# Merging the split-precision Q and K projection matmuls over a joint view of the activation halves, with two-step evacuation on the scalar and vector engines

A Trainium2 kernel in raw Bass, reviewed for correctness before it was run.

## The reference

~~~python
import jax, jax.numpy as jnp
from jax import lax
import numpy as np
D_MODEL = 1024
BATCH = 1
SEQ = 256
DEPTH = 2
CHUNK = 64
N_MIXERS = 2
POOL_WINDOWS = (2, 4, 8, 16)
N_POOL_GROUPS = len(POOL_WINDOWS)
POOL_GROUP_DIM = D_MODEL // N_POOL_GROUPS
HEAD_DIM = 64
N_HEADS = D_MODEL // HEAD_DIM
Q_BLOCK = 128
D_FF_DENSE = ((8 * D_MODEL // 3 + 127) // 128) * 128
N_EXPERTS = 8
TOP_K = 2
D_FF_EXPERT = 7 * D_MODEL // 2
RMS_EPS = 1e-6
N_POOL_LAYERS = (DEPTH + 1) // 2
N_ATTN_LAYERS = DEPTH // 2
N_DENSE_LAYERS = (DEPTH + 1) // 2
N_MOE_LAYERS = DEPTH // 2
NEG_INF = -1e30
kernel_name = "hybrid_pool_fox_moe_trunk"
def rms_norm(x, g):
    xf = x.astype(jnp.float32)
    y = xf * lax.rsqrt(jnp.mean(xf * xf, axis=-1, keepdims=True) + RMS_EPS)
    return (y * g.astype(jnp.float32)).astype(x.dtype)
def pool_mixer(h, w_group, scale):
    B, S, D = h.shape
    hf = h.astype(jnp.float32)
    cum = jnp.cumsum(hf, axis=1)
    t = jnp.arange(S)
    outs = []
    for g, w in enumerate(POOL_WINDOWS):
        sl = slice(g * POOL_GROUP_DIM, (g + 1) * POOL_GROUP_DIM)
        c = cum[:, :, sl]
        c_lag = jnp.pad(c, ((0, 0), (w, 0), (0, 0)))[:, :S]
        count = jnp.minimum(t + 1, w).astype(jnp.float32)
        mean = (c - c_lag) / count[None, :, None]
        outs.append(mean - hf[:, :, sl])
    pooled = jnp.stack(outs, axis=2).astype(h.dtype)
    mixed = jnp.einsum('bsgc,gcd->bsgd', pooled, w_group).reshape(B, S, D)
    return mixed * scale
def forgetting_attention(h, w_in, b_f, w_out):
    B, S, D = h.shape
    proj = h @ w_in
    q, k, v, f_logit = jnp.split(proj, [D, 2 * D, 3 * D], axis=-1)
    q = q.reshape(B, S, N_HEADS, HEAD_DIM)
    k = k.reshape(B, S, N_HEADS, HEAD_DIM)
    v = v.reshape(B, S, N_HEADS, HEAD_DIM)
    log_f = jax.nn.log_sigmoid((f_logit + b_f).astype(jnp.float32))
    c = jnp.cumsum(log_f, axis=1).transpose(0, 2, 1)
    n_blk = S // Q_BLOCK
    q_blocks = q.reshape(B, n_blk, Q_BLOCK, N_HEADS, HEAD_DIM).transpose(1, 0, 3, 2, 4)
    c_blocks = c.reshape(B, N_HEADS, n_blk, Q_BLOCK).transpose(2, 0, 1, 3)
    pos_k = jnp.arange(S)
    scale = HEAD_DIM ** -0.5
    def one_block(args):
        q_i, c_i, i = args
        pos_q = i * Q_BLOCK + jnp.arange(Q_BLOCK)
        logits = jnp.einsum('bhqd,bshd->bhqs', q_i, k).astype(jnp.float32) * scale
        logits = logits + c_i[..., :, None] - c[:, :, None, :]
        mask = pos_q[:, None] >= pos_k[None, :]
        logits = jnp.where(mask[None, None], logits, NEG_INF)
        p = jax.nn.softmax(logits, axis=-1).astype(v.dtype)
        return jnp.einsum('bhqs,bshd->bqhd', p, v)
    o = lax.map(one_block, (q_blocks, c_blocks, jnp.arange(n_blk)))
    o = o.transpose(1, 0, 2, 3, 4).reshape(B, S, D)
    return o @ w_out
def swiglu(h, w_gate, w_up, w_down):
    return (jax.nn.silu(h @ w_gate) * (h @ w_up)) @ w_down
def moe_swiglu(h, w_router, w_gate, w_up, w_down):
    logits = (h @ w_router).astype(jnp.float32)
    top_val, top_idx = lax.top_k(logits, TOP_K)
    top_w = jax.nn.softmax(top_val, axis=-1)
    gates = jnp.sum(jax.nn.one_hot(top_idx, N_EXPERTS, dtype=jnp.float32) * top_w[..., None], axis=-2)
    gates = gates.astype(h.dtype)
    out = jnp.zeros_like(h)
    for e in range(N_EXPERTS):
        out = out + gates[..., e:e + 1] * swiglu(h, w_gate[e], w_up[e], w_down[e])
    return out
def setup_inputs(seed: int = 0) -> dict:
    key = jax.random.key(seed)
    ks = jax.random.split(key, 16)
    D, H = D_MODEL, N_HEADS
    def nrm(k, shape, fan_in):
        return jax.random.normal(k, shape, jnp.float32) * (fan_in ** -0.5)
    x = jax.random.normal(ks[0], (BATCH, SEQ, D), jnp.float32)
    norm_g = 1.0 + 0.05 * jax.random.normal(ks[1], (DEPTH, 4, D), jnp.float32)
    pool_w = nrm(ks[2], (N_POOL_LAYERS, N_POOL_GROUPS, POOL_GROUP_DIM, POOL_GROUP_DIM), POOL_GROUP_DIM)
    pool_scale = 1.0 + 0.1 * jax.random.normal(ks[3], (N_POOL_LAYERS, D), jnp.float32)
    attn_w_in = nrm(ks[4], (N_ATTN_LAYERS, D, 3 * D + H), D)
    attn_b_f = 3.0 + 0.5 * jax.random.normal(ks[5], (N_ATTN_LAYERS, H), jnp.float32)
    attn_w_out = nrm(ks[6], (N_ATTN_LAYERS, D, D), D)
    ffn_w_gate = nrm(ks[7], (N_DENSE_LAYERS, D, D_FF_DENSE), D)
    ffn_w_up = nrm(ks[8], (N_DENSE_LAYERS, D, D_FF_DENSE), D)
    ffn_w_down = nrm(ks[9], (N_DENSE_LAYERS, D_FF_DENSE, D), D_FF_DENSE)
    moe_w_router = nrm(ks[10], (N_MOE_LAYERS, D, N_EXPERTS), D)
    moe_w_gate = nrm(ks[11], (N_MOE_LAYERS, N_EXPERTS, D, D_FF_EXPERT), D)
    moe_w_up = nrm(ks[12], (N_MOE_LAYERS, N_EXPERTS, D, D_FF_EXPERT), D)
    moe_w_down = nrm(ks[13], (N_MOE_LAYERS, N_EXPERTS, D_FF_EXPERT, D), D_FF_EXPERT)
    return {"x": x, "norm_g": norm_g, "pool_w": pool_w, "pool_scale": pool_scale,
            "attn_w_in": attn_w_in, "attn_b_f": attn_b_f, "attn_w_out": attn_w_out,
            "ffn_w_gate": ffn_w_gate, "ffn_w_up": ffn_w_up, "ffn_w_down": ffn_w_down,
            "moe_w_router": moe_w_router, "moe_w_gate": moe_w_gate,
            "moe_w_up": moe_w_up, "moe_w_down": moe_w_down}
def reference(x, norm_g, pool_w, pool_scale, attn_w_in, attn_b_f, attn_w_out,
              ffn_w_gate, ffn_w_up, ffn_w_down,
              moe_w_router, moe_w_gate, moe_w_up, moe_w_down):
    for i in range(DEPTH):
        slot = i // 2
        h = rms_norm(x, norm_g[i, 0])
        if i % N_MIXERS == 0:
            y = pool_mixer(h, pool_w[slot], pool_scale[slot])
        else:
            y = forgetting_attention(h, attn_w_in[slot], attn_b_f[slot], attn_w_out[slot])
        x = x + rms_norm(y, norm_g[i, 1])
        h = rms_norm(x, norm_g[i, 2])
        if i % 2 == 0:
            y = swiglu(h, ffn_w_gate[slot], ffn_w_up[slot], ffn_w_down[slot])
        else:
            y = moe_swiglu(h, moe_w_router[slot], moe_w_gate[slot], moe_w_up[slot], moe_w_down[slot])
        x = x + rms_norm(y, norm_g[i, 3])
    return x
_drawn_inputs = setup_inputs
def setup_inputs(seed=0):
    import zlib
    import numpy as np
    out = dict(_drawn_inputs(seed))
    spreads = {}
    factors = {}
    for name, (base, spread) in spreads.items():
        noise = np.random.default_rng([zlib.crc32(name.encode()), seed]).standard_normal(out[name].shape)
        drawn = base * np.exp(spread * noise) if base else spread * noise
        out[name] = __import__('jax').numpy.asarray(drawn.astype(out[name].dtype))
    for name, factor in factors.items():
        out[name] = (out[name] * factor).astype(out[name].dtype)
    return out
~~~

## The kernel before

This version passed the check below.

Parts that the change does not touch are left out, as marked.

~~~python
from contextlib import ExitStack, nullcontext
import numpy as np
import concourse.bass as bass
from concourse import mybir
P = 128
D = 1024
KB = D // P
T = 256
TB = T // P
HALF = 512
POOL_WINDOWS = (2, 4, 8, 16)
POOL_G = len(POOL_WINDOWS)
H = 16
HD = D // H
LO_ROW = 64
F_DENSE = 2816
FG = 256
N_FG = F_DENSE // FG
N_FS = 1 + (F_DENSE - FG) // HALF
LAST_FS = N_FS - 1
E = 8
F_EXP = 3584
N_EG = F_EXP // HALF
EPS = 1e-6
NEG_INF = -1e30
UNIT = 2048
RAW_SLOTS = 10
EXTRA_SLOTS = 5
SPLIT_SLOTS = 3
FFN_U0 = 1
V_U0 = FFN_U0 + 3 * N_FG
QK_U0 = V_U0 + 4
OUT_U0 = QK_U0 + H // 2
MOE_U0 = OUT_U0 + 4
ROUND_UNITS = 6 * N_EG
PAIRS = E // 2
X_PAIRS = 4
CAP = 128
CAP_B = 64
N_BG = 4
ELEMENTWISE = N_EG + N_BG
PAIR_UNITS = 2 * ROUND_UNITS
EXPERT_RING = [j % (RAW_SLOTS + EXTRA_SLOTS) for j in range(PAIR_UNITS)]
SELECT_STEPS = 11
AHEAD = 4
LAST_YG = 10
TABLE_STEPS = 13
FIRST_STEPS = TABLE_STEPS + 9
WHOLE_UNITS = 3
C_IDENT = 0
C_ONES = 128
C_TRIS = 256
C_MASK = 384
C_IOTA = 768
C_ALL = 896
WARM_START = (14, 3)
WARM = (8, 6, 4, 4, 3, 5)
# ... lines 58 to 89 left out
def trunk(nc, x_d, norm_g, pool_w, pool_scale, w_in, b_f, w_out, ffn_gate, ffn_up, ffn_down,
# ... lines 91 to 94 left out
    u32 = mybir.dt.uint32
    ALU = mybir.AluOpType
    ACT = mybir.ActivationFunctionType
    AX = mybir.AxisListType
    with ExitStack() as ctx:
        def sb(name, shape, dt=f32):
            return ctx.enter_context(nc.sbuf_tensor(name, shape, dt))
        def sem(name):
            return ctx.enter_context(nc.semaphore(name))
        with nc.sbuf_tensor("order", [P, 8], f32) as order, nc.sbuf_tensor("order_i", [P, 8], u32) as order_i:
            pass
        gain_t = sb("gain_t", [P, KB])
        gain_t0 = sb("gain_t0", [P, KB])
        sums = sb("sums", [P, 8, TB, 2])
        root_t = sb("root_t", [P, 8, TB])
        rstd = sb("rstd", [P, 8, TB])
        gain_t6 = sb("gain_t6", [P, KB])
        bf = sb("bf", [H, 1])
        with nc.sbuf_tensor("raw_lo", [P, RAW_SLOTS, UNIT], f32r) as raw_lo:
            pass
        raw = sb("raw", [P, RAW_SLOTS, UNIT])
        w_hi = sb("w_hi", [P, SPLIT_SLOTS, UNIT], f32r)
        x = sb("x", [P, TB, D])
        xn = sb("xn", [P, TB, D])
        with nc.sbuf_tensor("x_t", [P, KB, T], f32) as x_t:
            pass
        with nc.sbuf_tensor("h_e", [P, 2, KB, P], f32r) as h_e:
            pass
        h_hi = sb("h_hi", [P, KB, T], f32r)
        with nc.sbuf_tensor("raw_h", [P, UNIT], f32) as raw_h:
            pass
        with nc.sbuf_tensor("raw_h_lo", [P, UNIT], f32r) as raw_h_lo:
            pass
        with nc.sbuf_tensor("pool_y", [P, TB, D], f32) as pool_y:
            pass
        h_lo = sb("h_lo", [P, KB, T], f32r)
        with nc.sbuf_tensor("o_hi", [P, KB, T], f32r) as o_hi:
            pass
        y = sb("y", [P, TB, D])
        with nc.sbuf_tensor("gain", [P, 2, D], f32) as gain:
            pass
        h_b = sb("h_b", [P, KB, CAP_B])
        aT_b = sb("aT_b", [P, HALF])
        gain_last = sb("gain_last", [P, D])
        consts = sb("consts", [P, C_ALL])
        silu = sb("silu", [P, HALF])
        act = sb("act", [P, HALF])
        with nc.sbuf_tensor("aT_b2", [P, HALF], f32) as aT_b2:
            pass
        aT_hi = sb("aT_hi", [P, HALF], f32r)
        aT_lo = sb("aT_lo", [P, HALF], f32r)
        with nc.sbuf_tensor("small_w", [P, KB, H + E], f32) as small_w:
            pass
        ctab = sb("ctab", [P, 12, E])
        ahead = sb("ahead", [P, E, E])
# ... lines 150 to 152 left out
        with nc.sbuf_tensor("bands", [P, POOL_G, 3 * P], f32) as bands, \
                nc.sbuf_tensor("scale", [P, D], f32) as scale:
            pass
        with ExitStack() as attn:
            def sa(name, shape, dt=f32):
                return attn.enter_context(nc.sbuf_tensor(name, shape, dt))
            with nc.sbuf_tensor("w_hi_q", [P, UNIT], f32r) as w_hi_q:
                pass
            qk = sa("qk", [P, 2 * T])
            logit = sa("logit", [P, 2, 3 * P])
            pT = sa("pT", [P, 2, 3 * P])
# ... lines 164 to 172 left out
            with nc.sbuf_tensor("w_hi_h", [P, UNIT], f32r) as w_hi_h:
                pass
            head_row = sa("head_row", [LO_ROW + H, H, P], f32r)
            with nc.sbuf_tensor("silu_w", [P, HALF], f32) as silu_w, nc.sbuf_tensor("act_w", [P, HALF], f32) as act_w, \
                    nc.sbuf_tensor("aT_hi_w", [P, HALF], f32r) as aT_hi_w, \
                    nc.sbuf_tensor("aT_lo_w", [P, HALF], f32r) as aT_lo_w:
                pass
            with nc.sbuf_tensor("h_whole", [P, KB, T], f32) as h_whole:
                pass
            o_lo = sa("o_lo", [P, KB, T], f32r)
            with nc.sbuf_tensor("norm_rows", [KB, P], f32) as norm_rows, nc.sbuf_tensor("ident8", [KB, KB], f32) as ident8:
                pass
            with nc.sbuf_tensor("w_hi_v", [P, UNIT], f32r) as w_hi_v:
                pass
            v = sa("v", [P, TB, D])
            aT_hi_x = sa("aT_hi_x", [P, HALF], f32r)
# ... lines 189 to 213 left out
        with nc.sbuf_tensor("raw_extra_lo", [P, EXTRA_SLOTS - 1, UNIT], f32r) as raw_extra_lo:
            pass
        raw_extra = sb("raw_extra", [P, EXTRA_SLOTS - 1, UNIT])
        bank = [ctx.enter_context(nc.psum_tensor(f"bank{i}", [P, HALF], f32)) for i in range(8)]
# ... lines 218 to 252 left out
        mean_done = sem("mean_done")
        sqrt_done = sem("sqrt_done")
        gain_in = [sem("gain_in0"), sem("gain_in1")]
        out_in = sem("out_in")
        sq_done = sem("sq_done")
        dve = sem("dve")
        xn_done = sem("xn_done")
        tr_done = sem("tr_done")
        h_hi_done = sem("h_hi_done")
        h_lo_done = sem("h_lo_done")
        y0_psum = sem("y0_psum")
        y_done = sem("y_done")
        yg_done = sem("yg_done")
        x_done = sem("x_done")
        silu_done = sem("silu_done")
        act_done = sem("act_done")
        aT_psum = sem("aT_psum")
        aT_hi_done = sem("aT_hi_done")
        aT_lo_done = sem("aT_lo_done")
        small_hi = sem("small_hi")
        small_lo = sem("small_lo")
        f_psum = sem("f_psum")
        fz_done = sem("fz_done")
        fe_done = sem("fe_done")
        fl_done = sem("fl_done")
        ncT_done = sem("ncT_done")
        v_done = sem("v_done")
        q_done = sem("q_done")
        k_done = sem("k_done")
        s_psum = sem("s_psum")
        mx_done = sem("mx_done")
        exp_done = sem("exp_done")
        p_done = sem("p_done")
        pT_psum = sem("pT_psum")
        pT_done = sem("pT_done")
        o_psum = sem("o_psum")
        o_hi_done = sem("o_hi_done")
        o_lo_done = sem("o_lo_done")
        out_half = sem("out_half")
        x_front = sem("x_front")
        x_t_done = sem("x_t_done")
        lg_psum = sem("lg_psum")
        gap_done = sem("gap_done")
        gexp_done = sem("gexp_done")
        m_done = sem("m_done")
        rank_psum = sem("rank_psum")
        rtab_done = sem("rtab_done")
        pairs_done = sem("pairs_done")
        gates_done = sem("gates_done")
        rank_copied = sem("rank_copied")
        sel_done = sem("sel_done")
        gT_psum = sem("gT_psum")
        gT_done = sem("gT_done")
        he_psum = sem("he_psum")
        he_hi_done = sem("he_hi_done")
# ... lines 308 to 317 left out
        for u in range(MOE_U0):
            on_slot[u % RAW_SLOTS] += 32 if QK_U0 <= u < OUT_U0 else 16
            landed.append(on_slot[u % RAW_SLOTS])
        def moe_slot(j):
# ... lines 322 to 358 left out
        def hi_place(u):
            if u >= QK_U0:
                return u % SPLIT_SLOTS
            return (1, 3, 5, 4, 2, 0)[(u + 2) % 6]
# ... lines 363 to 423 left out
        def _(sp):
# ... lines 425 to 435 left out
            load(0, pool_w[0].rearrange("g (b p) n -> p (g b) n", p=P), FG)
            sp.dma_start(scale[:, :], pool_scale.to_broadcast([P, D])).then_inc(scale_in, 16)
            sp.dma_start(gain[:, 1, :], norm_g[0, 1:2, :].to_broadcast([P, D])).then_inc(pool_gain_in, 16)
            sp.dma_start(consts[:, :], consts_d).then_inc(consts_in, 16)
# ... lines 440 to 532 left out
        def _(sc):
            def split_hi(to, source, arrived, used):
                sc.wait_ge(raw_in[source], arrived)
                if used is not None:
                    sc.wait_ge(unit_used, used)
                nc.scalar.activation(to, raw_slot(source), ACT.Copy).then_inc(hi_ready, 1)
            def hi(u):
                split_hi(hi_slot(u), slot_of(u), landed[u], hi_free(u))
            def squares(n, tb):
# ... lines 542 to 561 left out
            def input_hi(phase, blocks=range(TB)):
                for b in [2 * tb + i for tb in blocks for i in range(2)]:
                    sc.wait_ge(tr_done, 4 * phase + b + 1)
                    nc.scalar.activation(input_part(h_hi, phase, b), bank_blocks(phase, b),
                                         ACT.Copy).then_inc(h_hi_done, 1)
            def gained(k, columns, tb):
                return nc.scalar.activation(h_whole[:, k, tb * P:(tb + 1) * P], columns, ACT.Copy, scale=gain_t[:, k:k + 1])
# ... lines 569 to 573 left out
            def dense_hi(tb):
# ... lines 575 to 577 left out
                tok = slice(tb * P, (tb + 1) * P)
                nc.scalar.activation(h_hi[:, :, tok], h_whole[:, :, tok], ACT.Copy).then_inc(h_hi_done, 1)
            sc.dma_start(norm_rows[:, :], norm_g[0, 0, :].rearrange("(k p) -> k p", p=P)).then_inc(row_in, 16)
            sc.dma_start(ident8[:, :], consts_d[0:KB, C_IDENT:C_IDENT + KB]).then_inc(row_in, 16)
# ... lines 582 to 586 left out
            for half in range(2):
                cols = slice(half * HALF, (half + 1) * HALF)
                nc.scalar.activation(xn[:, 0, cols], x[:, 0, cols], ACT.Copy, scale=rstd[:, 0, 0:1]).then_inc(xn_half, 1)
            sc.wait_ge(x_in[1], 16)
            squares(0, 1)
            pooled_squares(0)
            sc.wait_ge(gain_t0_done, 1)
            for b in (2, 3):
                sc.wait_ge(tr_done, b + 1)
                for i in range(4):
                    k = 4 * (b - 2) + i
                    step = nc.scalar.activation(h_whole[:, k, P:T], bank[b][:, i * P:(i + 1) * P], ACT.Copy,
                                                scale=gain_t0[:, k:k + 1])
                step.then_inc(whole_act, 1)
            sc.wait_ge(gain_t_in, 16)
# ... lines 602 to 608 left out
            dense_hi(0)
            hi(WHOLE_UNITS)
            sc.wait_ge(tr_done, 4 + 2 + 1)
            for k in range(4):
# ... lines 613 to 617 left out
            squares(2, 1)
            hi(WHOLE_UNITS + 1)
            sc.wait_ge(small_in, 64)
            nc.scalar.activation(wf2[:, :, 0:H], small_w[:, :, 0:H], ACT.Copy).then_inc(small_hi, 1)
            def silu_dense(s, tb):
                if tb == 0:
# ... lines 624 to 626 left out
                if s == 0:
                    for t in range(TB):
                        cols = slice(t * FG, (t + 1) * FG)
                        step = nc.scalar.activation(silu[:, cols], bank[4][:, cols], ACT.Silu, scale=rstd[:, 2, t:t + 1])
                    step.then_inc(silu_done, 1)
                else:
                    nc.scalar.activation(silu_d[tb][:, :], bank[tb][:, :], ACT.Silu,
                                         scale=rstd[:, 2, tb:tb + 1]).then_inc(silu_done, 1)
            def aT_high(to, q):
                sc.wait_ge(aT_psum, q)
                nc.scalar.activation(to[:, :], bank[2][:, :], ACT.Copy).then_inc(aT_hi_done, 1)
            def aT_high_dense(s, tb):
                sc.wait_ge(aT_psum, at_f(s, tb))
# ... lines 640 to 642 left out
                elif s > 0:
                    sc.wait_ge(unit_used, u_down(s - 1) + units_f(s - 1))
                nc.scalar.activation(aT_dense(s, tb)[0][:, :], bank[2 + tb][:, :], ACT.Copy).then_inc(aT_hi_done, 1)
            split_dense = [WHOLE_UNITS + 2]
            def hi_upto(u):
                while split_dense[0] <= u:
                    hi(split_dense[0])
                    split_dense[0] += 1
            sc.wait_ge(rstd_done, 2)
# ... lines 652 to 671 left out
            input_hi(2, [0])
            post_squares(3, 1, ffn_out, (unit_used, V_U0), in_xn, after=5)
            squares(4, 1)
            hi_upto(QK_U0)
            input_hi(2, [1])
            sc.wait_ge(fz_done, 1)
            nc.scalar.activation(fe[:, :], fe[:, :], ACT.Exp, scale=-1.0).then_inc(fe_done, 1)
            sc.wait_ge(fe_done, 1)
            nc.scalar.activation(fl[:, :], fe[:, :], ACT.Ln, bias=1.0).then_inc(fl_done, 1)
            for half in range(2):
                sc.wait_ge(unit_used, V_U0 + half + 3)
                for tb in range(TB):
                    nc.scalar.activation(v[:, tb, half * HALF:(half + 1) * HALF], bank[4 + 2 * tb + half][:, :],
                                         ACT.Copy).then_inc(v_done, 1)
                if half == 0:
                    hi(QK_U0 + 1)
            def pT_copy(j):
                for i in range(2):
                    sc.wait_ge(pT_psum, 2 * j + i + 1)
                    if j > 0:
                        sc.wait_ge(o_psum, j)
                    nc.scalar.activation(pT[:, i, :], bank[4 + i][:, 0:3 * P], ACT.Copy).then_inc(pT_done, 1)
            def out_hi(j):
                sc.wait_ge(o_psum, j + 1)
                nc.scalar.activation(o_hi[:, j, :], bank[6][:, 0:T], ACT.Copy).then_inc(o_hi_done, 1)
            for j in range(H // 2):
                hi(QK_U0 + j + 2)
                sc.wait_ge(unit_used, QK_U0 + j + 1)
                if j > 0:
                    sc.wait_ge(s_psum, 2 * j)
                nc.scalar.activation(qk[:, 0:T], bank[0][:, 0:T], ACT.Copy, scale=HD ** -0.5).then_inc(q_done, 1)
                if j > 0:
                    pT_copy(j - 1)
                    out_hi(j - 1)
                for i in range(2):
                    for b in range(TB):
                        sc.wait_ge(mx_done, 2 * j + i + 1)
                        nc.scalar.activation(logit[:, i, b * P:(2 * b + 1) * P], logit[:, i, b * P:(2 * b + 1) * P],
                                             ACT.Exp, bias=nmx[:, j, 2 * i + b:2 * i + b + 1],
                                             accum_out=den[:, j, 2 * i + b:2 * i + b + 1]).then_inc(exp_done, 1)
            hi(OUT_U0 + 2)
            pT_copy(H // 2 - 1)
            out_hi(H // 2 - 1)
            hi(OUT_U0 + 3)
            def attn_out(tb, half):
                return bank[(3, 7, 1, 2)[2 * tb + half]][:, :]
            hi(MOE_U0)
            sc.wait_ge(eps_done, 1)
            nc.scalar.activation(root_t[:, 6, 1:2], root_t[:, 7, 0:1], ACT.Sqrt).then_inc(sqrt_done, 1)
            post_squares(5, 0, attn_out, (y0_psum, 3), in_xn, after=7)
            for half in range(2):
                sc.wait_ge(*((out_half, 1), (unit_used, MOE_U0))[half])
                nc.scalar.activation(in_xn(1, half), attn_out(1, half), ACT.Square,
                                     accum_out=sums[:, 5, 1, half:half + 1]).then_inc(sq_done, 1)
                if half == 0:
                    sc.wait_ge(sq_done, sq_at(5, 1) - 1)
                    nc.scalar.activation(root_t[:, 6, 0:1], sums[:, 5, 1, 0:1], ACT.Copy, scale=1.0 / D,
                                         bias=EPS).then_inc(mean_done, 1)
            sc.wait_ge(mean_done, 1)
            sc.wait_ge(sq_done, sq_at(5, 1))
            nc.scalar.activation(root_t[:, 5, 0:1], sums[:, 5, 1, 1:2], ACT.Sqrt, scale=1.0 / D,
                                 bias=root_t[:, 6, 0:1]).then_inc(sqrt_done, 1)
            def residual_copied(tb):
                for b in (2 * tb, 2 * tb + 1):
                    sc.wait_ge(tr_done, 4 * 3 + b + 1)
                    nc.scalar.activation(input_part(x_t, 3, b), bank_blocks(3, b), ACT.Copy).then_inc(x_t_done, 1)
            for tb in range(TB):
                residual_copied(tb)
                squares(6, tb)
            sc.wait_ge(sq_done, sq_at(6, 1))
            sc.wait_ge(x_done, 6)
            nc.scalar.activation(root_t[:, 5, :], sums[:, 6, :, 0], ACT.Sqrt, scale=1.0 / D,
                                 bias=root_t[:, 7, 0:1]).then_inc(sqrt_done, 1)
            for j in range(1, 3):
                hi(MOE_U0 + j)
            def he_hi(p, ahead=0):
                for i in range(2):
                    sc.wait_ge(he_psum, p * 3 + (3 * ahead + i + 1))
                    nc.scalar.activation(h_e[:, 0, 4 * i:4 * i + 4, :], bank_blocks(3, 6 + i),
                                         ACT.Copy).then_inc(he_hi_done, 1)
            he_hi(0)
            sc.wait_ge(gap_done, 1)
            nc.scalar.activation(gtmp[:, :, 1:2], gtmp[:, :, 0:1], ACT.Exp).then_inc(gexp_done, 1)
            hi(MOE_U0 + 3)
            nc.scalar.activation(root_t[:, 7, 1:2], consts[:, C_ONES:C_ONES + 1], ACT.Silu)
            pairs = [None]
            def pair(p):
# ... lines 759 to 782 left out
                for s in range(N_BG):
                    hi_to(min(before_transpose(s) + 2, ROUND_UNITS - 1))
                    aT_high_a(s, 0)
                    if s == 1:
                        sc.wait_ge(gT_psum, p * 2 + 1)
                        nc.scalar.activation(gselT[:, :], bank[3][:, 0:T], ACT.Copy).then_inc(gT_done, 1)
                    if s < N_BG - 1:
                        hi_to(last_gate(s + 1) + 2)
# ... lines 791 to 794 left out
                nc.scalar.activation(h_b[:, :, :], bank[6][:, :].rearrange("p (k c) -> p k c", c=CAP_B),
                                     ACT.Copy).then_inc(h_b_done, 1)
                sc.wait_ge(unit_used, used(ROUND_UNITS - 1))
                nc.scalar.activation(ye[:, 0:HALF], bank[4][:, :], ACT.Copy).then_inc(ye_act, 1)
                for s in range(N_BG):
                    n = b_cols(s) // 2
# ... lines 801 to 803 left out
                    if s == 0:
                        sc.wait_ge(gT_psum, p * 2 + 2)
                        nc.scalar.activation(gselT[:, :], bank[3][:, 0:T], ACT.Copy).then_inc(gT_done, 1)
                if is_pair(p, PAIRS - 1):
                    sc.wait_ge(pairs_done, 1)
# ... lines 809 to 813 left out
                sc.wait_ge(b_used, used_b(p, 2 * ROUND_UNITS - 1))
                nc.scalar.activation(ye[:, 0:HALF], bank[4][:, :], ACT.Copy).then_inc(ye_act, 1)
                with pair_follows(sc, p, pairs):
                    hi_e(ROUND_UNITS + 2)
# ... lines 818 to 835 left out
        def _(ve):
# ... lines 837 to 841 left out
            def split_lo(high, source, ready):
                ve.wait_ge(hi_ready, ready)
                nc.vector.tensor_tensor(lo_slot(source), raw_slot(source), high.bitcast(f32),
                                        ALU.subtract).then_inc(lo_ready, 1)
            def lo(u):
                split_lo(hi_slot(u), slot_of(u), u + 1 - WHOLE_UNITS)
            def lo_half(u, half):
# ... lines 849 to 854 left out
            def root(n, first, blocks=1):
# ... lines 856 to 880 left out
                else:
                    link(last)
            def quick_root(n, first, blocks, sqrt_at, mean=False):
                m, half_m, r, t, s = (root_t[:, i, first * (blocks > 1):first * (blocks > 1) + blocks] for i in (0, 1, 2, 3, 5))
                total = sums[:, n, first:first + blocks, 0]
# ... lines 886 to 983 left out
            dense_lo(0)
            lo(WHOLE_UNITS)
            dense_lo(1)
            root(2, 0)
# ... lines 988 to 1019 left out
            def lo_upto(u):
                while split_dense[0] <= u:
                    lo(split_dense[0])
                    split_dense[0] += 1
            ve.wait_ge(rstd_done, 2)
# ... lines 1025 to 1054 left out
            lo_upto(V_U0 + 2)
            root(4, 1)
            norm_x(4, 1)
            lo_half(V_U0 + 3, 1)
            input_lo(2, [1])
            ve.wait_ge(small_in, 64)
            ve.wait_ge(f_psum, 1)
            link(nc.vector.tensor_scalar(fz[:, :], bank[1][0:H, 0:T], bf[:, 0:1], None, ALU.add))
            nc.vector.scalar_tensor_tensor(fe[:, :], fz[:, :], -1.0, fz[:, :], ALU.mult, ALU.max).then_inc(fz_done, 1)
            link(nc.vector.tensor_scalar(fz[:, :], fz[:, :], -1.0, 0.0, ALU.mult, ALU.max))
            lo(QK_U0)
            ve.wait_ge(fl_done, 1)
            link(nc.vector.tensor_tensor(fz[:, :], fz[:, :], fl[:, :], ALU.add))
            nc.vector.tensor_tensor_scan(ncT[:, :], fz[:, :], fz[:, :], 0.0, ALU.add, ALU.bypass).then_inc(dve, 1)
            steps[0] += 1
            nc.vector.memset(ncT2[:, :].bitcast(f32), 0.0).then_inc(dve, 1)
            steps[0] += 1
            ve.wait_ge(dve, steps[0])
            link(nc.vector.tensor_copy(ncT2[0:H, :], ncT[:, :]))
            nc.vector.tensor_tensor(ncT2[LO_ROW:LO_ROW + H, :], ncT[:, :], ncT2[0:H, :].bitcast(f32),
                                    ALU.subtract).then_inc(ncT_done, 1)
            lo(QK_U0 + 1)
            def out_lo(j):
                ve.wait_ge(o_hi_done, j + 1)
                nc.vector.tensor_tensor(o_lo[:, j, :], bank[6][:, 0:T], o_hi[:, j, :].bitcast(f32),
                                        ALU.subtract).then_inc(o_lo_done, 1)
            for j in range(H // 2):
                ve.wait_ge(unit_used, QK_U0 + j + 1)
                if j > 0:
                    ve.wait_ge(s_psum, 2 * j)
                nc.vector.tensor_copy(qk[:, T:2 * T], bank[3][:, 0:T]).then_inc(k_done, 1)
                lo(QK_U0 + j + 2)
                for i in range(2):
                    ve.wait_ge(s_psum, 2 * j + i + 1)
                    if j > 0:
                        ve.wait_ge(pT_psum, 2 * (j - 1) + i + 1)
                    for b in range(TB):
                        step = nc.vector.tensor_tensor_reduce(
                            out=logit[:, i, b * P:(2 * b + 1) * P], in0=bank[1 + i][:, b * P:(2 * b + 1) * P],
                            in1=consts[:, C_MASK + b * P:C_MASK + (2 * b + 1) * P], scale=1.0, scalar=NEG_INF,
                            op0=ALU.add, op1=ALU.max, accum_out=mx[:, j, 2 * i + b:2 * i + b + 1])
                    link(step)
                    nc.vector.tensor_scalar(nmx[:, j, 2 * i:2 * i + 2], mx[:, j, 2 * i:2 * i + 2], -1.0, None,
                                            ALU.mult).then_inc(mx_done, 1)
                if j > 0:
                    out_lo(j - 1)
                for i in range(2):
                    ve.wait_ge(exp_done, 4 * j + 2 * i + 2)
                    link(nc.vector.reciprocal(rden[:, j, 2 * i:2 * i + 2], den[:, j, 2 * i:2 * i + 2]))
                    for b in range(TB):
                        lt = logit[:, i, b * P:(2 * b + 1) * P]
                        step = nc.vector.tensor_scalar(lt, lt, rden[:, j, 2 * i + b:2 * i + b + 1], None, ALU.mult)
                    step.then_inc(p_done, 1)
            lo(OUT_U0 + 2)
            out_lo(H // 2 - 1)
            lo(OUT_U0 + 3)
            def attn_out(tb, half):
                return bank[(3, 7, 1, 2)[2 * tb + half]][:, :]
# ... lines 1113 to 1165 left out
            for tb in range(TB):
                nc.vector.tensor_scalar(sel[:, tb, :], iota, pos0[:, tb, :], rstd[:, 6, tb:tb + 1],
                                        ALU.is_equal, ALU.mult).then_inc(sel_ready, 1)
            lo(MOE_U0)
            nc.vector.tensor_copy(rank[:, :, :], rank_ps).then_inc(rank_copied, 1)
            ve.wait_ge(rank_psum, 2)
# ... lines 1172 to 1181 left out
            he_lo(0, halves=[0])
            lo(MOE_U0 + 1)
            he_lo(0, halves=[1])
            lo(MOE_U0 + 2)
            lo(MOE_U0 + 3)
            def shares():
                ve.wait_ge(rank_copied, 2)
# ... lines 1189 to 1311 left out
        def _(pe):
            mm = nc.tensor.matmul
            def three(out, a_hi, a_lo, b_hi, b_lo, first, last):
                mm(out, a_hi, b_hi, start=first, stop=False)
                mm(out, a_hi, b_lo, start=False, stop=False)
# ... lines 1317 to 1347 left out
            pe.wait_ge(row_in, 32)
            mm(bank[7][:, 0:KB], norm_rows[:, :], ident8[:, :], start=True, stop=True).then_inc(row_psum, 1)
            keep_warm(WARM_START[1], ones)
            pe.wait_ge(bands_in, 16)
# ... lines 1352 to 1423 left out
            def ffn_down(s, i, blocks, between=None):
                hi, lo = weights(u_down(s) + i, D)
                for tb in blocks:
                    for half in range(2):
                        cols = slice(half * HALF, (half + 1) * HALF)
                        for f in range(2):
                            high, low = aT_dense(s, 0 if s == 0 else tb)
                            at = f * T + tb * P if s == 0 else (2 * i + f) * P
                            step = three(bank[4 + 2 * tb + half][:, :], high[:, at:at + P], low[:, at:at + P],
                                         hi[:, f, cols], lo[:, f, cols], s == 0 and f == 0,
                                         s == LAST_FS and i == 1 and f == 1)
                        if half == 0 and between is not None:
# ... lines 1436 to 1467 left out
            def v_unit(i, blocks=range(TB)):
                hi, lo = weights(V_U0 + i, HALF)
                for tb in blocks:
                    tok = slice(tb * P, (tb + 1) * P)
                    for k in range(4):
                        kb = 4 * (i % 2) + k
                        step = three(bank[4 + 2 * tb + i // 2][:, :], h_hi[:, kb, tok], h_lo[:, kb, tok],
                                     hi[:, k, :], lo[:, k, :], kb == 0, kb == KB - 1)
                if TB - 1 in blocks:
                    step.then_inc(unit_used, 1)
            def forget(tb):
                tok = slice(tb * P, (tb + 1) * P)
                for k in range(KB):
                    step = three(bank[1][0:H, tok], wf2[:, k, 0:H], wf2[:, k, H:2 * H], h_hi[:, k, tok],
                                 h_lo[:, k, tok], k == 0, k == KB - 1)
                return step
            pe.wait_ge(small_lo, 2)
# ... lines 1485 to 1495 left out
            v_unit(3, [1])
            def heads_transposed(j):
                if j == 0:
                    pe.wait_ge(v_done, 4)
                for i in range(2):
                    pe.wait_ge(p_done, 2 * j + i + 1)
                    if j > 0:
                        pe.wait_ge(pT_done, 2 * (j - 1) + i + 1)
                    for c in range(3):
                        step = nc.tensor.transpose(bank[4 + i][:, c * P:(c + 1) * P], logit[:, i, c * P:(c + 1) * P],
                                                   ident)
                    step.then_inc(pT_psum, 1)
            def head_outputs(j):
                if j > 0:
                    pe.wait_ge(o_lo_done, j)
                for i in range(2):
                    pe.wait_ge(pT_done, 2 * j + i + 1)
                    c = (2 * j + i) * HD
                    to = bank[6][i * HD:(i + 1) * HD, :]
                    mm(to[:, 0:T], v[:, 0, c:c + HD], pT[:, i, 0:T], start=True, stop=False)
                    step = mm(to[:, P:T], v[:, 1, c:c + HD], pT[:, i, T:3 * P], start=False, stop=True)
                step.then_inc(o_psum, 1)
            for j in range(H // 2):
                hi, lo = weights(QK_U0 + j, T)
                for i in range(2):
                    for k in range(KB):
                        cols = slice(i * P, (i + 1) * P)
                        step = three(bank[3 * i][:, 0:T], hi[:, k, cols], lo[:, k, cols],
                                     h_hi[:, k, :], h_lo[:, k, :], k == 0, k == KB - 1)
                step.then_inc(unit_used, 1)
                def logits(i, b):
                    return bank[1 + i][:, b * P:b * P + (b + 1) * P]
                if j > 0:
                    pe.wait_ge(mx_done, 2 * (j - 1) + 2)
                else:
                    pe.wait_ge(ncT_done, 1)
                    pe.wait_ge(heads_in, 16)
                for b in range(TB):
                    for i in range(2):
                        mm(logits(i, b), head_row[:, 2 * j + i, :], ncT2[:, 0:(b + 1) * P], start=b == 0, stop=False)
                if j > 0:
                    heads_transposed(j - 1)
                pe.wait_ge(q_done, j + 1)
                pe.wait_ge(k_done, j + 1)
                for b in range(TB):
                    for i in range(2):
                        h0 = i * HD
                        step = mm(logits(i, b), qk[h0:h0 + HD, b * P:(b + 1) * P], qk[h0:h0 + HD, T:T + (b + 1) * P],
                                  start=False, stop=b == TB - 1)
                        if b == TB - 1:
                            step.then_inc(s_psum, 1)
                if j > 0:
                    head_outputs(j - 1)
            def out_part(w, tb):
                hi, lo = weights(OUT_U0 + w, D)
                tok = slice(tb * P, (tb + 1) * P)
                for half in range(2):
                    cols = slice(half * HALF, (half + 1) * HALF)
                    for i in range(2):
                        k = 2 * w + i
                        step = three(bank[(3, 7, 1, 2)[2 * tb + half]][:, :], o_hi[:, k, tok], o_lo[:, k, tok],
                                     hi[:, i, cols], lo[:, i, cols], k == 0, k == KB - 1)
                    if w == 3 and tb == 1 and half == 0:
                        step.then_inc(out_half, 1)
# ... lines 1560 to 1588 left out
            def router(tb):
                for k in range(KB):
                    if k % 4 == 0:
                        pe.wait_ge(x_t_done, 2 * tb + k // 4 + 1)
                    step = mm(bank[4 + tb][:, 0:P], x_t[:, k, tb * P:(tb + 1) * P], repeated(wr_g[:, k, :]),
                              start=(k == 0), stop=(k == KB - 1))
                step.then_inc(lg_psum, 1)
# ... lines 1596 to 1601 left out
            both = [repeated(mboth[:, tb, :]) for tb in range(TB)]
            mm(bank[5][:, 0:P], before, both[0], start=True, stop=True)
            mm(bank[5][:, P:2 * P], ones, both[0], start=True, stop=False)
            mm(bank[5][:, P:2 * P], before, both[1], start=False, stop=True).then_inc(rank_psum, 1)
            mm(bank[4][:, 0:P], ones, both[0], start=True, stop=False)
            mm(bank[4][:, 0:P], ones, both[1], start=False, stop=True).then_inc(rank_psum, 1)
            def gather(ready, slots):
                pe.wait_ge(sel_ready, ready)
                for k in range(KB):
                    at = (k % (HALF // slots)) * slots
                    for tb in range(TB):
                        step = mm(bank[6 + k * slots // HALF][:, at:at + slots], xn[:, tb, k * P:(k + 1) * P],
                                  sel[:, tb, 0:slots], start=(tb == 0), stop=(tb == 1))
                    if at + slots == HALF:
# ... lines 1616 to 1623 left out
            def expert_in(p, j, s, banks, units, tokens=None):
                n = b_cols(s)
                for u in units:
                    if tokens is not None and u in (0, 2):
                        pe.wait_ge(he_lo_done, tokens + u // 2)
                    hi, lo = weights_e(p, j + u, n)
                    for i in range(UNIT // n):
                        k = u * (UNIT // n) + i
# ... lines 1632 to 1862 left out
_INS = ["x", "norm_g", "pool_w", "pool_scale", "attn_w_in", "attn_b_f", "attn_w_out", "ffn_w_gate", "ffn_w_up",
# ... lines 1864 to 1885 left out
def kernel(**inputs):
# ... lines 1887 to 1890 left out
    for name, a in [(n, np.ascontiguousarray(inputs[n])) for n in _INS] + list(_constants().items()):
        arrays[f"in_{name}"] = a
        args.append(nc.dram_tensor(f"in_{name}", a.shape, mybir.dt.from_np(a.dtype), kind="ExternalInput").ap())
    args.append(nc.dram_tensor("out_x", (1, T, D), mybir.dt.float32, kind="ExternalOutput").ap())
# ... lines 1895 to 1898 left out
~~~

## The change

The Q and K projections use a split-precision product of three matmuls per 128-row block. The change merges two of them. A view `h_both` lies over the adjacent `h_hi` and `h_lo`, so one 512-column matmul computes hi·h_hi into columns 0:T of the bank and hi·h_lo into T:2T. A second, 256-column matmul adds lo·h_hi to the first half. The scalar engine then copies the T:2T half to `qk` and the vector engine adds the 0:T half; Q's evacuation can start as soon as its own bank is complete.

~~~diff
--- before.py
+++ after.py
@@ -118,8 +118,10 @@
         xn = sb("xn", [P, TB, D])
         with nc.sbuf_tensor("x_t", [P, KB, T], f32) as x_t:
             pass
         with nc.sbuf_tensor("h_e", [P, 2, KB, P], f32r) as h_e:
+            pass
+        with nc.sbuf_tensor("h_both", [P, 2, KB, T], f32r) as h_both:
             pass
         h_hi = sb("h_hi", [P, KB, T], f32r)
         with nc.sbuf_tensor("raw_h", [P, UNIT], f32) as raw_h:
             pass
@@ -276,8 +278,11 @@
         fe_done = sem("fe_done")
         fl_done = sem("fl_done")
         ncT_done = sem("ncT_done")
         v_done = sem("v_done")
+        q_psum = sem("q_psum")
+        q_part = sem("q_part")
+        k_part = sem("k_part")
         q_done = sem("q_done")
         k_done = sem("k_done")
         s_psum = sem("s_psum")
         mx_done = sem("mx_done")
@@ -695,12 +700,14 @@
                 sc.wait_ge(o_psum, j + 1)
                 nc.scalar.activation(o_hi[:, j, :], bank[6][:, 0:T], ACT.Copy).then_inc(o_hi_done, 1)
             for j in range(H // 2):
                 hi(QK_U0 + j + 2)
-                sc.wait_ge(unit_used, QK_U0 + j + 1)
+                sc.wait_ge(q_psum, j + 1)
                 if j > 0:
                     sc.wait_ge(s_psum, 2 * j)
-                nc.scalar.activation(qk[:, 0:T], bank[0][:, 0:T], ACT.Copy, scale=HD ** -0.5).then_inc(q_done, 1)
+                nc.scalar.activation(qk[:, 0:T], bank[0][:, T:2 * T], ACT.Copy, scale=HD ** -0.5).then_inc(q_part, 1)
+                sc.wait_ge(unit_used, QK_U0 + j + 1)
+                nc.scalar.activation(qk[:, T:2 * T], bank[3][:, T:2 * T], ACT.Copy).then_inc(k_part, 1)
                 if j > 0:
                     pT_copy(j - 1)
                     out_hi(j - 1)
                 for i in range(2):
@@ -1078,12 +1085,13 @@
                 ve.wait_ge(o_hi_done, j + 1)
                 nc.vector.tensor_tensor(o_lo[:, j, :], bank[6][:, 0:T], o_hi[:, j, :].bitcast(f32),
                                         ALU.subtract).then_inc(o_lo_done, 1)
             for j in range(H // 2):
-                ve.wait_ge(unit_used, QK_U0 + j + 1)
-                if j > 0:
-                    ve.wait_ge(s_psum, 2 * j)
-                nc.vector.tensor_copy(qk[:, T:2 * T], bank[3][:, 0:T]).then_inc(k_done, 1)
+                ve.wait_ge(q_part, j + 1)
+                nc.vector.scalar_tensor_tensor(qk[:, 0:T], bank[0][:, 0:T], HD ** -0.5, qk[:, 0:T], ALU.mult,
+                                               ALU.add).then_inc(q_done, 1)
+                ve.wait_ge(k_part, j + 1)
+                nc.vector.tensor_tensor(qk[:, T:2 * T], bank[3][:, 0:T], qk[:, T:2 * T], ALU.add).then_inc(k_done, 1)
                 lo(QK_U0 + j + 2)
                 for i in range(2):
                     ve.wait_ge(s_psum, 2 * j + i + 1)
                     if j > 0:
@@ -1519,10 +1527,12 @@
                 hi, lo = weights(QK_U0 + j, T)
                 for i in range(2):
                     for k in range(KB):
                         cols = slice(i * P, (i + 1) * P)
-                        step = three(bank[3 * i][:, 0:T], hi[:, k, cols], lo[:, k, cols],
-                                     h_hi[:, k, :], h_lo[:, k, :], k == 0, k == KB - 1)
+                        mm(bank[3 * i][:, :], hi[:, k, cols], h_both[:, :, k, :], start=k == 0, stop=False)
+                        step = mm(bank[3 * i][:, 0:T], lo[:, k, cols], h_hi[:, k, :], start=False, stop=k == KB - 1)
+                    if i == 0:
+                        step.then_inc(q_psum, 1)
                 step.then_inc(unit_used, 1)
                 def logits(i, b):
                     return bank[1 + i][:, b * P:b * P + (b + 1) * P]
                 if j > 0:
~~~

## The check

The check is the build for the chip, then a run in the instruction-level simulator with its race detector on. The run must end, and the outputs must be finite and agree with the reference within bounds. The ways it can end:

A. it passes
B. a data race: two accesses to the same memory (SBUF, PSUM or DRAM) that nothing orders, a PSUM bank conflict among them
C. a semaphore race: a wait that different increments can meet, or an increment or clear that is not ordered with a wait and can change what the wait sees
D. deadlock or hang: instructions wait on each other for ever, whether the build finds the cycle, the simulator stops, or the run times out
E. NaN or inf turns up in an output or on the way
F. wrong values: finite, but they differ from the reference by more than the check allows
G. a read of memory that was never written or still holds another tile's data, or an access out of bounds
H. the build refuses the kernel: no space, an operand or instruction that the hardware rules do not allow, or a check of the builder such as low-precision accumulation
I. the chip stops the program with an error

## The review, before the run

**Aliasing of `h_both`.** This is the least trusted place, because the values depend on `h_lo` starting exactly where `h_hi` ends.
- `h_both` is opened and closed just before `h_hi = sb(...)`, so it starts at the same address.
- `h_hi` holds 8·256·4 = 8192 bytes per partition. Between `h_hi` and `h_lo` only closed tensors appear (`raw_h`, `raw_h_lo`, `pool_y`).
- `h_both[:, 0]` is therefore `h_hi` and `h_both[:, 1]` is `h_lo`. If the halves were swapped, the sum of the three products would be the same.
- All of `h_hi` and `h_lo` is already read by `v_unit` earlier on PE, so writes to both are ordered and initialised.
- Later reuse of that memory comes after the last QK matmul, as before.

**Shapes and build.**
- The moving operand `h_both[:, :, k, :]` is [P, 2, 256], 512 columns, and the output is one full bank.
- A flat output with a 3-D moving operand seems to have precedent in `repeated(wr_g[:, k, :])` into `bank[4 + tb][:, 0:P]`. The body of `repeated` is not shown.
- f32r matmuls 512 columns wide already run in `v_unit`.
- No tensor is written under the name `h_both`. That leaves a small build risk.

**PSUM accumulation.**
- At k=0 the 512-wide matmul has `start=True`, which clears the bank's bits and sets all 512 columns. Every later matmul adds.
- Columns T:2T never see `stop=True`. `head_outputs` already leaves columns 0:P of bank 6 without one and reads them, and the Trainium skill's PSUM page says `last_mm` has no observable effect.

**Bank conflicts.**
- Scalar reads bank 0 after `q_psum` while PE fills bank 3, a different bank.
- Vector reads bank 0 only after `q_part`. Scalar may then read bank 3, again a different bank.
- Vector reads bank 3 after `k_part`.
- PE rewrites banks 0 and 3 on the next trip only after `pe.wait_ge(q_done, j + 1)` and `pe.wait_ge(k_done, j + 1)`. These cover the scalar reads transitively.

**The `qk` buffer.**
- Both scalar writes follow `sc.wait_ge(s_psum, 2 * j)`. PE increments `s_psum` twice per trip, so trip j-1's logits have finished reading.
- Vector's in-place adds follow `q_part` and `k_part`. While vector updates 0:T, scalar writes T:2T, which is disjoint.
- On trip 0 `qk` overlays `w_hi_q`. `q_psum >= 1` follows every V unit in PE order, and those units waited for their lo splits, so vector's reads of that slot are finished too.

**Semaphore counts.** `q_psum`, `q_part` and `k_part` each rise by one per trip, from one engine, against `j + 1`. `unit_used`, `q_done` and `k_done` keep their totals.

**Deadlock, trip j.**
- PE's QK matmuls need the split of unit QK_U0+j. Vector made it two trips earlier, or before the loop for the first two units.
- Scalar's `hi(QK_U0 + j + 2)` and both copies need nothing from vector's trip j.
- Vector's adds need only those copies. PE then passes `q_done` and `k_done`.
- `pT_copy(j - 1)` needs transposes that PE issues before waiting for `q_done`. `out_hi(j - 1)` needs `o_psum` = j, after trip j's logits, and scalar has already posted `q_part` and `k_part` by then. No cycle appears.

**Dropped vector waits.** `unit_used` is reached through `k_part`, and `s_psum` through `q_part` and vector's own wait on the previous trip.

**Operands and numerics.**
- Each vector instruction has one PSUM input, and all operands start at partition 0.
- Argument order matches the existing `scalar_tensor_tensor` on `fe`.
- Q scales both parts by 0.125 and K scales neither. The same three products are summed, differing only in fp32 rounding order.

**Residual doubt.** An omitted use of the upper halves of banks 0 or 3, or a builder rule on the new view.

A 88%, B 3%, C 1%, D 1%, E 0.5%, F 2%, G 1%, H 3%, I 0.5%.

Forecast: A

## The result

The version read memory that it had not written, or went out of bounds.

~~~text
RuntimeError: Attempt to read data for sbuf tensor h_both (id: 22) accessed memory that's potentially conflicting with
  - h_hi (line 101, 
~~~

## The repair

A later version passed the same check. Against the failing version:

~~~diff
--- before.py
+++ after.py
@@ -114,28 +114,27 @@
             pass
         raw = sb("raw", [P, RAW_SLOTS, UNIT])
         w_hi = sb("w_hi", [P, SPLIT_SLOTS, UNIT], f32r)
         x = sb("x", [P, TB, D])
         xn = sb("xn", [P, TB, D])
         with nc.sbuf_tensor("x_t", [P, KB, T], f32) as x_t:
             pass
         with nc.sbuf_tensor("h_e", [P, 2, KB, P], f32r) as h_e:
             pass
-        with nc.sbuf_tensor("h_both", [P, 2, KB, T], f32r) as h_both:
-            pass
-        h_hi = sb("h_hi", [P, KB, T], f32r)
-        with nc.sbuf_tensor("raw_h", [P, UNIT], f32) as raw_h:
-            pass
-        with nc.sbuf_tensor("raw_h_lo", [P, UNIT], f32r) as raw_h_lo:
-            pass
-        with nc.sbuf_tensor("pool_y", [P, TB, D], f32) as pool_y:
-            pass
-        h_lo = sb("h_lo", [P, KB, T], f32r)
+        with nc.sbuf_tensor("h_front", [P, KB, T], f32r):
+            with nc.sbuf_tensor("raw_h", [P, UNIT], f32) as raw_h:
+                pass
+            with nc.sbuf_tensor("raw_h_lo", [P, UNIT], f32r) as raw_h_lo:
+                pass
+            with nc.sbuf_tensor("pool_y", [P, TB, D], f32) as pool_y:
+                pass
+        h_both = sb("h_both", [P, 2, KB, T], f32r)
+        h_hi, h_lo = (h_both[:, i, :, :] for i in range(2))
         with nc.sbuf_tensor("o_hi", [P, KB, T], f32r) as o_hi:
             pass
         y = sb("y", [P, TB, D])
         with nc.sbuf_tensor("gain", [P, 2, D], f32) as gain:
             pass
         h_b = sb("h_b", [P, KB, CAP_B])
         aT_b = sb("aT_b", [P, HALF])
         gain_last = sb("gain_last", [P, D])
         consts = sb("consts", [P, C_ALL])
~~~

## Why

**The fault.** The change makes a further name for bytes that are already named. `with nc.sbuf_tensor("h_both", [P, 2, KB, T], f32r) as h_both:` is opened and closed, and then `h_hi = sb("h_hi", [P, KB, T], f32r)` and later `h_lo = sb("h_lo", [P, KB, T], f32r)` are allocated over the same range. By allocation order `h_both` covers 2·8·256·4 = 16384 bytes per partition. `h_hi` has the first 8192 and `h_lo` the next 8192.

The values of the two halves are written through the two short names. Before the Q and K loop the scalar engine fills the first half with `input_hi(2, [0])` and `input_hi(2, [1])`, which write `input_part(h_hi, phase, b)`. The vector engine's `input_lo` supplies the `h_lo` half; its body is not printed.

`h_both` is a new name with one use: `mm(bank[3 * i][:, :], hi[:, k, cols], h_both[:, :, k, :], start=k == 0, stop=False)`. That use is a read, and no instruction ever writes `h_both`.

The simulator keeps account of which tensor the bytes belong to, and it refuses a plain matmul's read through a tensor whose bytes belong to another. When the matmul reads, the first half belongs to `h_hi`. The message says this: a read for `h_both` "accessed memory that's potentially conflicting with" `h_hi`. The first execution of that line, at j = 0, i = 0, k = 0, already meets the condition.

Opening and closing a tensor to overlay memory is not the fault by itself. `x_t` and `h_e` are made in the same way over the same region, and the kernel before the change passed with them. Both are written under their own names before use, by `residual_copied` and `he_hi`. `h_both` is an overlay that is only read.

**The repair.** Two lines remove the fault: `h_both = sb("h_both", [P, 2, KB, T], f32r)` and `h_hi, h_lo = (h_both[:, i, :, :] for i in range(2))`. There is now one tensor, and `h_hi` and `h_lo` are slices of it. Every write that used to go to `h_hi` or `h_lo` is a write to `h_both`, so the wide read finds bytes that belong to the tensor it names.

The `h_front` block does not cure the message. It reserves 8192 bytes while `raw_h`, `raw_h_lo` and `pool_y` are opened, so those three still lie over the `h_lo` half. Without it they would start over the `h_hi` half; that layout was not run.

By the same arithmetic the addresses do not move, and no instruction, semaphore or loop changes. The bytes read are therefore the ones the failing version would have read. The repair satisfies the checker's accounting rather than correcting data. It also makes the adjacency of the halves a property of one shape instead of allocation order.

The repaired version keeps the merged matmuls, `q_psum`, `q_part`, `k_part` and the two-step evacuation, and it passed. Those parts needed no change.

**Not settled.** The message is cut after `h_hi (line 101,`, so it does not show whether `h_lo` was listed too. The printed part names neither the instruction nor the trip; the instruction follows from `h_both` having a single use.

## On a chip

Probably only the checker objects: the Trainium skill's page "SBUF — State Buffer" describes an engine operand as a start address with step and count pairs, with no tensor name in it, so the matmul would read the bytes of `h_hi` and `h_lo`. That the halves are adjacent rests on the code's allocation order, and that the order of accesses suffices rests on the repaired version passing with the same synchronisation; no chip run is shown.

## The review in hindsight

The review called this place the least trusted and computed the addresses correctly, but it closed the question with the wrong test. The step is: "All of `h_hi` and `h_lo` is already read by `v_unit` earlier on PE, so writes to both are ordered and initialised." That shows the bytes were written, but under other names. It was assumed that initialised bytes may be read through any tensor that covers them.

The review then stated the decisive fact, "No tensor is written under the name `h_both`", and filed it as "a small build risk" with 1% for G. The simulator refuses a plain matmul's read of bytes that still belong to another tensor, so that fact pointed to G.

The printed code offered the comparison. `h_e` is written in `he_hi`, `x_t` in `residual_copied` and `h_whole` in `gained`, each under its own name. `h_both` had a reader and no writer.

The conclusions about banks, semaphores and values were borne out: the repair left all of that unchanged and passed.

## What to carry to other kernels

When a change adds an overlay tensor, list its writers and readers by name as well as by address. Here the simulator refused an overlay that was read but never written under its own name, although by the review's reasoning the bytes were initialised, adjacent and ordered. If the same data is needed in two shapes, allocate one tensor and take slices of it, and keep other overlays of that region at their old offsets.
